# A change to a kernel

A Trainium2 kernel in raw Bass. Each change is traced through the code before it is run; then its result is given, and at the end why.

## The inputs

From the reference program:

~~~python
D_MODEL = 1024
BATCH = 1
SEQ = 256
DEPTH = 1
DEC_BATCH = 8
DEC_SEQ = 4
PAST_LEN = 1024
PAGE_SIZE = 128
MLA_HEADS = 8
MLA_NOPE = 64
MLA_ROPE = 32
MLA_V = 64
Q_LORA = 384
KV_LORA = 256
MLA_SCALE = (MLA_NOPE + MLA_ROPE) ** -0.5
DSA_HEADS = 8
DSA_KV_HEADS = 2
DSA_HEAD_DIM = 64
DSA_SCALE = DSA_HEAD_DIM ** -0.5
IDX_HEADS = 8
IDX_DIM = 64
IDX_ROPE = 32
IDX_TOPK_MAX = 256
IDX_W_SCALE = (IDX_HEADS * IDX_DIM) ** -0.5
REL_BUCKETS = 32
REL_MAX_DIST = 128
PEER_HEADS = 8
PEER_NKEYS = 128
PEER_EXPERTS = PEER_NKEYS * PEER_NKEYS
PEER_QDIM = 256
PEER_HALF = PEER_QDIM // 2
PEER_TOPK = 16
PEER_CHUNK = 256
ROPE_THETA = 10000.0
NORM_EPS = 1e-6
Q_BLOCK = 128
SPLITS = (Q_LORA, KV_LORA, MLA_ROPE, DSA_HEADS * DSA_HEAD_DIM, DSA_KV_HEADS * DSA_HEAD_DIM,
          DSA_KV_HEADS * DSA_HEAD_DIM, IDX_HEADS * IDX_DIM, IDX_DIM, IDX_HEADS)
D_IN = sum(SPLITS)
MIX_WIDTH = MLA_HEADS * MLA_V + DSA_HEADS * DSA_HEAD_DIM
kernel_name = 'hybrid_mla_dsa_peer_step'
~~~

The reference program's inputs, by name, type and shape:

~~~text
x_prompt: float32 [1, 256, 1024]
x_sample: float32 [8, 4, 1024]
cache_ckv: float32 [1, 80, 128, 256]
cache_krope: float32 [1, 80, 128, 32]
cache_k: float32 [1, 80, 128, 2, 64]
cache_v: float32 [1, 80, 128, 2, 64]
cache_kidx: float32 [1, 80, 128, 64]
page_table: int32 [8, 8]
rel_bias: float32 [32, 8]
g_attn: float32 [1, 1024]
w_in: float32 [1, 1024, 2024]
g_q: float32 [1, 384]
w_uq: float32 [1, 384, 768]
g_kv: float32 [1, 256]
w_uk: float32 [1, 256, 8, 64]
w_uv: float32 [1, 256, 8, 64]
w_out: float32 [1, 1024, 1024]
g_ffn: float32 [1, 1024]
w_pq: float32 [1, 1024, 2048]
peer_keys: float32 [1, 8, 2, 128, 128]
peer_u: float32 [1, 16384, 1024]
peer_v: float32 [1, 16384, 1024]
g_final: float32 [1024]
~~~

## The kernel

This version passes the check below. Parts that the changes do not touch are left out, as marked.

~~~python
import math
from contextlib import ExitStack
import numpy as np
import concourse.bass as bass
from concourse import mybir
F32 = mybir.dt.float32
U32 = mybir.dt.uint32
I32 = mybir.dt.int32
ALU = mybir.AluOpType
ACT = mybir.ActivationFunctionType
AX = mybir.AxisListType
DM, SEQ, NB, NT, PAST, PAGE = 1024, 256, 8, 4, 1024, 128
NPG = PAST // PAGE
# ... lines 14 to 25 left out
KEYS, EXPERTS, PTOP = 128, 128 * 128, 16
P = [128, 128, NB * NT]
# ... lines 28 to 32 left out
ZC = [512, 512, 512, DIN - 1536]
# ... lines 34 to 43 left out
SHARED = 4800
NW = 2
CW = 256
RU, RV, RD = 7, 9, 4
PAIR = 2
WIDE = 128 // PAIR
RC = 8 * PAIR
GELU_LAG, SUM_LAG, V_LAG = 3, 6, 5
W_IN, W_PQ, W_HEADS, W_PROMPT, W_INDEX, W_MID = 1, 2, 4, 5, 4, {"m": 4, "d": 2}
GB, GRP, BLK, SUB = 4, 2, 256, 4
STEPS = GRP * SUB
CHOOSE, EARLY = 2, 40
# ... lines 56 to 70 stand in the diff
    U_USE.append(U_PLACE[:n].count(U_PLACE[n]))
N_SLOTS = sum(SLOTS)
V_PLACE = [n % RV for n in range(N_SLOTS)]
V_USE = [n // RV for n in range(N_SLOTS)]
V_LAST = [n - RV for n in range(N_SLOTS)]
END_X, END_GUEST, END_ROW = N_SLOTS - 5, N_SLOTS - 4, N_SLOTS - 1
V_END = {END_X: RU, END_GUEST: RU + 1, END_ROW: U_PLACE[N_SLOTS - 7]}
for i, n in enumerate(V_END):
    V_PLACE[n], V_USE[n] = RV + i, 0
for n in (N_SLOTS - 3, N_SLOTS - 2):
# ... lines 81 to 87 stand in the diff
    ctx = ExitStack()
    with ctx:
        def sb(name, shape, dt=F32):
            return ctx.enter_context(nc.sbuf_tensor(name, shape, dt))
        def sem(name):
            return ctx.enter_context(nc.semaphore(name))
# ... lines 94 to 102 left out
        g_ffn = sb("g_ffn_sb", [128, DM])
        g_fin = sb("g_fin_sb", [128, DM])
# ... lines 105 to 115 left out
        more_u = sb("more_u", [128, DM])
# ... lines 117 to 128 left out
        page_sb = small[0:1, 128:128 + NB * NPG].bitcast(I32)
# ... lines 130 to 142 left out
        kr_2 = sb("kr_2", [128, BLK])
# ... lines 144 to 154 stand in the diff
        qp_t = [qb_t, qn_t]
        shared = sb("shared", [128, SHARED])
        used = [0]
        def carve(base, at, parts, *shape):
            n = int(np.prod(shape))
# ... lines 160 to 211 left out
        sc = region("sc", 128, 4, KEYS)
# ... lines 213 to 235 left out
        junk = [z[:, 0:DM], shared[:, 0:DM], shared[0:32, 2 * DM:3 * DM]]
        x_root = [small[0:128, 5 + t:6 + t] for t in range(3)]
        x_in_sb = [x[0], x[1], shared[0:32, DM:2 * DM]]
# ... lines 239 to 242 left out
        acc = ctx.enter_context(nc.psum_tensor("acc", [128, DM], F32))
        xr_even = ctx.enter_context(nc.psum_tensor("xr_even", [128, DM], F32))
        xr = [xr_even[:, :], xr_odd[:, :]]
# ... lines 246 to 256 left out
        def ready(eng, name):
            n = turn[name]
            eng.wait_ge(bank_full[n % NRING], n // NRING + 1)
            return banks[n % NRING]
        def drained(ins, name):
            ins.then_inc(bank_free[turn[name] % NRING], 1)
        def read_done(eng, name):
            n = turn[name]
            eng.wait_ge(bank_free[n % NRING], n // NRING + 1)
        class Signal:
# ... lines 267 to 269 left out
            def send(self, ins, step):
                self.sent += 1
                assert self.at[step] == self.sent, (self.at, step)
                ins.then_inc(self.sem, self.unit)
            def wait(self, eng, step):
                eng.wait_ge(self.sem, self.at[step] * self.unit)
        tiles = [0, 1, 2]
# ... lines 277 to 287 left out
        x_in = [sem(f"x{t}_in") for t in tiles]
# ... lines 289 to 297 stand in the diff
        kv_in = [sem(f"kv_pages{i}_in") for i in range(4)]
# ... lines 299 to 301 left out
        x_root_ready = Signal("x_root_ready", tiles)
        cq_ready = Signal("cq_ready", tiles)
# ... lines 304 to 316 left out
        wexp_ready = Signal("wexp_ready", [0])
# ... lines 318 to 324 stand in the diff
        first_pair_scored = sem("first_two_heads_of_a_quad_scored")
# ... lines 326 to 328 left out
        chain_v, chain_a = sem("vector_chain"), sem("scalar_chain")
# ... lines 330 to 348 left out
        u_in = [sem(f"u{i}_in") for i in range(RU + 2)]
        v_in = [sem(f"v{i}_in") for i in range(RV + len(V_END))]
        dots_done = sem("dots_done")
        spread_done, sums_done = sem("spread_weights_of_quads_done"), sem("sums_of_quads_done")
        bias_s_in = sem("sample_bias_in")
        y_ready = Signal("y_ready", tiles)
        y_square = Signal("square_sums_of_sample_y_ready", [2])
        handovers = {}
        class Experts:
# ... lines 358 to 383 stand in the diff
        V = nc.vector
# ... lines 385 to 387 left out
        def tr(o, i):
            return T.transpose(o, i, ident[0:i.shape[0], 0:i.shape[0]])
        @block.tensor
        def _(pe):
# ... lines 392 to 409 left out
            def next_tiles_z(c, first, end):
                w, o = lodged(pe, "in", c), acc[:, 512 * (c % 2):512 * (c % 2) + ZC[c]]
                if first == 0 and c > 1:
                    z1_kept_done.wait(pe, c - 2)
                for k in range(first, end):
                    i = mm(o, xt_in[1][:, k, :], w[:, k, 0:ZC[c]], k == 0, k == 7)
                if end == 8:
                    z1_done.send(i, c)
            def z_product_of_sample(c):
                w, b = lodged(pe, "in", c), take(pe, ("z2", c))
                for k in range(8):
                    for q in range(4):
                        m = min(128, ZC[c] - 128 * q)
                        i = mm(b[32 * q:32 * q + 32, 0:m], xt_in[2][:, k, :], w[:, k, 128 * q:128 * q + m], k == 0, k == 7)
                full(i, ("z2", c))
            def sum_slot(t, n):
# ... lines 426 to 428 left out
                if u == BASE[t] // PAIR:
                    if t:
                        y_ready.wait(pe, t - 1)
# ... lines 432 to 452 left out
            experts = Experts("PE", sum_slot, SUM_LAG)
            share = experts.share
            def first_turn(c):
                read_done(pe, ("wo", c, 0))
                b = take(pe, ("x2", 0, c))
# ... lines 458 to 460 left out
                full(i, ("x2", 0, c))
# ... lines 462 to 468 stand in the diff
                    full(i, (what, t, c))
            def chunk_wait(key):
                n = CHUNKS.index(key)
                pe.wait_ge(w_in_slot[place(n)], chunk_count(n))
                return wslots[place(n)]
            def heads_part(t):
# ... lines 475 to 496 left out
                b = take(pe, ("qb", t))
                for r in range(HR):
                    i = tr(b[:, r * n:(r + 1) * n], qb_pairs[0:n, r * 128:(r + 1) * 128])
# ... lines 500 to 507 stand in the diff
                b = take(pe, ("qn", t))
# ... lines 509 to 645 left out
            def sample():
# ... lines 647 to 663 left out
                def transposed(kind, e):
                    if kind == "m":
                        pe.wait_ge(lat_in[e % 3], 32 * (e // 3 + 1) * 2 * GB)
# ... lines 667 to 673 left out
                def logits(kind, e):
                    g, last = e // SUB, e % SUB == SUB - 1
# ... lines 676 to 690 left out
                    else:
                        pe.wait_ge(kv_in[e % 4], 16 * (e // 4 + 1) * 2 * GB)
# ... lines 693 to 708 left out
                def attend(kind, e):
                    last = e % SUB == SUB - 1
# ... lines 711 to 805 left out
            def first_query_product():
                pe.wait_ge(first_pq_in, 32)
                pe.wait_ge(keys_in, 16)
                for h, part in enumerate("ab"):
                    b = take(pe, ("pq", part, 0))
                    for q in range(2):
                        for k in range(8):
                            i = mm(b[:, q * 128:(q + 1) * 128], first_pq[h][:, k, q * 128:(q + 1) * 128], xt[0][:, k, :], k == 0, k == 7)
                    full(i, ("pq", part, 0))
                    next_tiles_z(1, 4 + h, 5 + h)
                    read_done(pe, ("pq", part, 0))
                    b = take(pe, ("sc", part, 0))
                    for q in range(2):
                        i = mm(b[:, q * 128:(q + 1) * 128], qp_t[0][:, 2 * h + q, :], keys_t[:, 2 * h + q, :])
                    full(i, ("sc", part, 0))
            def query_product(c, t):
                n = P[t]
                b = take(pe, ("pq", c, t))
                for half in range(2 if t == 2 else 0):
                    w = chunk_wait((t, "pq", 2 * c + half))
                    for k in range(8):
                        i = blocks_of_sample(b, half, xt[t][:, k, :], w[:, k, :], k)
                    if half == 0:
                        w_even_used.send(i, (t, "pq", 2 * c))
                        share(W_PQ)
                for q in range(4 if t < 2 else 0):
                    w = lodged(pe, "pq", c)[:, q // 2, :, :] if t == 0 else chunk_wait((t, "pq", 2 * c + q // 2))
                    j = q % 2
                    for k in range(8):
                        i = mm(b[:, q * n:(q + 1) * n], w[:, k, j * 128:(j + 1) * 128], xt[t][:, k, 0:n], k == 0, k == 7)
                    if t and q == 1:
                        w_even_used.send(i, (t, "pq", 2 * c))
                        share(W_PQ)
                full(i, ("pq", c, t))
                if t:
                    share(W_PQ)
                read_done(pe, ("pq", c, t))
                if t == 2:
                    b = take(pe, ("pqt", c, t))
                    full(tr(b[:, 0:128], q_pre[c % 2]), ("pqt", c, t))
                    read_done(pe, ("pqt", c, t))
                if t == 2:
                    quad = ("sc", c // 2, t)
                    b = banks[turn[quad] % NRING] if c % 2 else take(pe, quad)
                    for half in range(2):
                        for j in range(2):
                            g = 32 * (2 * (c % 2) + j)
                            i = mm(b[g:g + 32, half * 128:(half + 1) * 128], qp_t[c % 2][:, 2 * j + half, 0:n],
                                   keys_t[:, 4 * c + 2 * j + half, :])
                    if c % 2:
                        full(i, quad)
                    else:
                        i.then_inc(first_pair_scored, 1)
                    return
                b = take(pe, ("sc", c, t))
                for j in range(4):
                    i = mm(b[0:n, j * 128:(j + 1) * 128], qp_t[c % 2][:, j, 0:n], keys_t[:, 4 * c + j, :])
                full(i, ("sc", c, t))
            pe.wait_ge(first_in, FIRST_IN)
            pe.wait_ge(x_in[0], 16)
# ... lines 866 to 868 left out
            for c in range(4):
                z_product(0, c)
                if c in (1, 2):
                    pe.wait_ge(x_in[c], 16)
# ... lines 873 to 878 left out
            for t in tiles:
# ... lines 880 to 890 left out
                if t == 0:
# ... lines 892 to 894 left out
                    next_tiles_z(1, 2, 3)
# ... lines 896 to 929 stand in the diff
                i = mm(b[32 * q:32 * q + 32, 0:1], sel32, small[:, 12:13])
            full(i, ("ysum",))
        @block.scalar
        def _(act):
            def copy(name, o, i, last=True, scale=1.0):
# ... lines 935 to 946 left out
            def keep_z2(c):
                b, last = ready(act, ("z2", c)), ZC[c] - 384
                copy(None, z2_kept[c][0:96, :], b[0:96, 0:128], False, x_root[2][0:96, :])
                copy(("z2", c), z2_kept[c][96:128, 0:last], b[96:128, 0:last], scale=x_root[2][96:128, :])
            def gelu_slot(t, n):
# ... lines 952 to 955 left out
                act.wait_ge(dots_done, n + 1)
# ... lines 957 to 967 left out
            experts = Experts("Activation", gelu_slot, GELU_LAG)
# ... lines 969 to 973 left out
            def y_root(t):
                n = P[t]
                a = small[0:n, 12:13]
                if t == 2:
                    A.activation(small[:, 14:15], eps, ACT.Sqrt)
# ... lines 979 to 985 stand in the diff
                    b = ready(act, ("ysum",))
                    root_ready.send(A.activation(a, b[:, 0:1], ACT.Sqrt, bias=eps, scale=1.0 / DM), ("y", t))
                    return
                link(A, A.activation(junk, acc[0:n, :], ACT.Square, accum_out=a))
                root_ready.send(A.activation(a, a, ACT.Sqrt, bias=eps[0:n, :], scale=1.0 / DM), ("y", t))
            def split(a, m, n):
                return a.rearrange("p (a b) -> p a b", a=m)[:, :, 0:n]
            def x_evac(what, t):
                o = xt[t]
                for c in range(2):
                    b = ready(act, (what, t, c))
                    copy((what, t, c), o[:, 4 * c:4 * c + 4, :], split(b[:, 0:4 * P[t]], 4, P[t]))
# ... lines 998 to 1004 left out
            def heads_part(t):
# ... lines 1006 to 1017 left out
                copy(None, kk_t[:, r0:r0 + n], b[0:QKD, 256:256 + n], False)
# ... lines 1019 to 1027 stand in the diff
                copy(("qn", t), qn_t[:, :, 0:n], split(b[:, 0:4 * n], 4, n))
                for c in range(2):
                    b = ready(act, ("qq", t, c))
                    if t < 2:
                        copy(("qq", t, c), qq_t[:, 4 * c:4 * c + 4, 0:n], split(b[0:QKD, 0:4 * n], 4, n))
# ... lines 1033 to 1050 left out
            def prompt(t):
# ... lines 1052 to 1081 left out
                def values():
                    b = ready(act, ("uv", t))
                    copy(("uv", t), mix_t[t][:, 0:4, :], b[:, :].rearrange("p (a b) -> p a b", b=128))
# ... lines 1085 to 1113 left out
            def sample():
# ... lines 1115 to 1139 left out
                def outputs(kind, e):
                    k = ready(act, (kind + "spt", e))
                    last = e % SUB == SUB - 1
# ... lines 1143 to 1159 left out
                for kind in "md":
# ... lines 1161 to 1163 left out
                    for e in range(STEPS):
# ... lines 1165 to 1176 left out
                        share(W_MID[kind])
                    factors(kind, 1)
# ... lines 1179 to 1185 stand in the diff
                g = gt[:, h:h + m, :]
                act.wait_ge(gate_sub, CHOSEN[t] + p + 1)
                A.activation(g, g, ACT.Exp, scale=1.0 if t else small[:, 4:5]).then_inc(gate_exp, 1)
            def queries(c, t):
                name = ("pq", c, t)
                b = ready(act, name)
                if t == 2:
                    copy(name, q_pre[c % 2], b[:, 0:128])
                    name = ("pqt", c, t)
                    b = ready(act, name)
                if c > 1 and t == 2:
                    if c == 2:
                        act.wait_ge(first_pair_scored, 1)
                    else:
                        ready(act, ("sc", 0, t))
                elif c > 1:
                    ready(act, ("sc", c - 2 if t or c > 2 else "b", t))
                copy(name, qp_t[c % 2][:, :, 0:P[t]], split(b[:, 0:4 * P[t]], 4, P[t]))
# ... lines 1204 to 1218 left out
            for t in tiles:
# ... lines 1220 to 1228 left out
                if t:
                    for c in range(4):
                        share(W_IN)
                if t == 0:
                    act.wait_ge(consts_in, CONSTS_IN)
                    b = ready(act, ("x2", 0, 1))
                    for k in range(4):
# ... lines 1236 to 1258 stand in the diff
                        copy(("pq", part, 0), qp_t[0][:, 2 * h:2 * h + 2, :], split(b[:, 0:256], 2, 128))
                    gate_exps(t, 0)
# ... lines 1261 to 1266 left out
                    for c in range(4):
# ... lines 1268 to 1272 left out
                        if c == 1:
                            queries(3, t)
                        experts.advance(CHOOSE)
# ... lines 1276 to 1286 stand in the diff
                k, j = n % RC, n % PAIR if t < 2 else 0
                u = u_ring[U_PLACE[n]]
                dve.wait_ge(u_in[U_PLACE[n]], (U_USE[n] + 1) * 16)
                V.tensor_tensor_reduce(out=u, in0=u, in1=xr[j], scale=1.0, scalar=0.0,
                                       op0=ALU.mult, op1=ALU.add, accum_out=dots[:, k:k + 1]).then_inc(dots_done, 1)
            def replicate(t, slots):
                if t:
                    dve.wait_ge(dots_done, BASE[t])
# ... lines 1295 to 1301 stand in the diff
            def mean_square(src, width, col, junk):
                n = src.shape[0]
                a = small[0:n, col:col + 1]
                link(V, V.tensor_tensor_reduce(out=junk, in0=src, in1=src, scale=1.0, scalar=0.0, op0=ALU.mult,
                                               op1=ALU.add, accum_out=a))
                return V.tensor_scalar(a, a, 1.0 / width, EPS, ALU.mult, ALU.add)
            def norm(src, gain, o, col):
                a = small[0:src.shape[0], col:col + 1]
                return V.scalar_tensor_tensor(out=o, in0=src, scalar=a, in1=gain, op0=ALU.mult, op1=ALU.mult)
            def rms(src, gain, o, step, sig, t):
                square_ready.send(mean_square(src, DM, 4, o), step)
                root_ready.wait(dve, step)
                a = small[0:src.shape[0], 4:5]
                link(V, V.reciprocal(a, a))
                sig.send(norm(src, gain, o, 4), t)
                sig.wait(dve, t)
# ... lines 1318 to 1328 left out
            def finish(t):
                root_ready.wait(dve, ("y", t))
                a = small[:, 12:13]
# ... lines 1332 to 1342 stand in the diff
                if t == 0:
# ... lines 1344 to 1361 left out
                for r in range(HR):
                    i = V.tensor_copy(free(qb_pairs[0:n, r * 128:r * 128 + 1], (64, 2), (1, 64)),
                                      free(zt[0:n, O_QB + r * HD:O_QB + r * HD + 1], (HR * HD, 2), (1, HD)))
                    if r == HR - 1:
# ... lines 1366 to 1374 stand in the diff
                for i in range(3):
                    share(W_HEADS)
# ... lines 1377 to 1386 left out
            def prompt(t):
# ... lines 1388 to 1390 left out
                first = mask
                for g in range(HG[t]):
                    read_done(dve, ("idx", t, g))
                    for j in range(hp):
# ... lines 1395 to 1397 left out
                        first = iscore[:, 0:nk]
# ... lines 1399 to 1404 left out
                def best(r):
                    src = iwork[:, 0:nk] if r else iscore[:, 0:nk]
# ... lines 1407 to 1459 left out
                for n in range(2 * HG[t] + 1 if t else 0):
# ... lines 1461 to 1471 left out
                    share(W_PROMPT)
            def sample():
                wexp_ready.send(V.tensor_tensor(free(wexp[:, 0, 0:1], (32, NB), (NT, NH), (1, NT)),
                                                free(small[0:32, 16:17], (0, NB), (1, NH), (0, NT)),
                                                free(rep[:, 0, 0:1], (32, NB), (NT, NH), (1, NT)), ALU.mult), 0)
# ... lines 1477 to 1482 stand in the diff
                                    free(qb_t[q, 0, 0:1], (NT, NB), (128, HR), (1, NT)), DSA_SCALE, None, ALU.mult)
# ... lines 1484 to 1486 left out
                for q in range(GB):
# ... lines 1488 to 1492 left out
                    drained(V.tensor_scalar(relu_s[g], k[:, :], 0.0, wcol[:, g:g + 1], ALU.max, ALU.mult), ("is", b, g))
# ... lines 1494 to 1576 left out
            def top16(score, work, values, index, last=None):
# ... lines 1578 to 1584 left out
                if last:
                    drained(i, last)
# ... lines 1587 to 1595 left out
            def best_keys(t, h0, m, name):
                n, b = 128, ready(dve, name)
                top16([b[0:n, j * 128:(j + 1) * 128] for j in range(2 * m)], [sc[0:n, j, :] for j in range(2 * m)],
                      [sv[0:n, 2 * h0 + j, :] for j in range(2 * m)], [si_u[0:n, 2 * h0 + j, :] for j in range(2 * m)], name)
            def choose(t, p, pause):
# ... lines 1601 to 1653 left out
            def x_turned(t):
                for c in range(2):
                    b = ready(dve, ("x", t, c))
                    drained(V.tensor_tensor(xt_in[t][:, 4 * c:4 * c + 4, :], b[:, 0:4 * P[t]].rearrange("p (a b) -> p a b", a=4),
                                            free(g_turned[:, 4 * c:4 * c + 1], (1, 4), (0, P[t])), ALU.mult), ("x", t, c))
            dve.wait_ge(first_in, FIRST_IN)
            for t in tiles:
                n = P[t]
                dve.wait_ge(x_in[t], 16)
# ... lines 1663 to 1674 left out
            for t in tiles:
# ... lines 1676 to 1681 left out
                    prompt(t)
# ... lines 1683 to 1689 stand in the diff
                    for q in range(4 if t == 2 else 1):
# ... lines 1691 to 1693 left out
                    drained(i, ("wo", c, t))
                    share(W_IN)
                for c in range(2):
                    read_done(dve, ("wo", c, t))
                if t == 0:
# ... lines 1699 to 1718 stand in the diff
                        dve.wait_ge(z1_out, 16)
                        replicate(0, [1])
                        best_keys(t, 0, 1, ("sc", "a", 0))
                        ready(dve, ("pq", "b", 0))
                        choose(t, 0, lambda: None)
# ... lines 1724 to 1739 stand in the diff
            read_done(pool, ("bias", 2))
# ... lines 1741 to 1748 left out
            def fetch_v(n):
# ... lines 1750 to 1754 left out
                if n == END_X:
                    pool.wait_ge(sums_done, BASE[2] // PAIR + 1)
                elif n in V_END:
                    pool.wait_ge(dots_done, max(m for m in range(N_SLOTS) if U_PLACE[m] == V_END[n]) + 1)
                elif n >= RV:
                    pool.wait_ge(sums_done, V_LAST[n] // PAIR + 1)
# ... lines 1761 to 1764 left out
            for t in tiles:
                for j in range(SLOTS[t]):
# ... lines 1767 to 1769 left out
                    if n in (2, 6):
                        ready(pool, ("pq", {2: 1, 6: 2}[n], 0))
                    if n == U_GUESTS[0][0]:
# ... lines 1773 to 1778 stand in the diff
                        out=u_ring[U_PLACE[n]], out_offset=None, in_=inp["peer_u"],
                        in_offset=bass.IndirectOffsetOnAxis(ap=eid[t][:, j:j + 1], axis=0)).then_inc(u_in[U_PLACE[n]], 16)
                    if n >= V_LAG:
                        fetch_v(n - V_LAG)
            for n in range(BASE[2] + SLOTS[2] - V_LAG, BASE[2] + SLOTS[2]):
                fetch_v(n)
        @block.sync
        def _(sp):
            def load(o, i, s):
                sp.dma_start(o, i).then_inc(s, 16)
            def bcast(src, n):
                return bass.AP(src.tensor, src.offset, [[0, 128], [1, n]])
            sp.dma_start(x[0][:, :], inp["x_prompt"][0, 0:128, :]).then_inc(x_in[0], 16)
# ... lines 1792 to 1809 left out
            def chunk(n):
                t, w, c = CHUNKS[n]
                load(wslots[place(n)].rearrange("p k c -> p (k c)"), inp["w_" + w][c, :, :], w_in_slot[place(n)])
            def chunk_used(n):
                t, w, c = CHUNKS[n]
                if c % 2 == 0:
                    w_even_used.wait(sp, CHUNKS[n])
# ... lines 1817 to 1831 stand in the diff
                for name, src in (("ckv", ckv_nat[0:n, t, :]), ("kr", kk[0:n, IDX:QKD]), ("k", zt[0:n, O_KB:O_KB + 128]),
                                  ("v", zt[0:n, O_VB:O_VB + 128]), ("ki", kk[0:n, 0:IDX])):
                    o = out[name + "_p"][t * 128:(t + 1) * 128, :] if t < 2 else out[name + "_s"]
                    sp.dma_start(o, src).then_inc(stored_z, 16)
            def page(table, pg, o, arrived):
                sp.dma_start(o, table[bass.ds(pg, 1), :, :].rearrange("a p c -> p (a c)")).then_inc(arrived, 16)
            def page_id(at):
                return sp.value_load(page_sb[0:1, at], min_val=0, max_val=inp["cache_kv"].shape[0] - 1)
# ... lines 1840 to 1852 left out
            def step_pages(kind, e, ids=None):
                for q in range(GB):
                    for p in range(2):
                        pg = ids[2 * q + p] if ids else page_of[q * NPG + e % SUB * 2 + p]
                        if kind == "m":
                            page(inp["cache_ckv"], pg, nat_c[e % 3][:, q, p, :], lat_in[e % 3])
                            page(inp["cache_krope"], pg, kr_t[e % 3][32 * q:32 * q + 32, p * PAGE:(p + 1) * PAGE], lat_in[e % 3])
                        else:
                            page(inp["cache_kv"], pg, nat_c[(3, 2, 0, 1)[e % 4]][:, q, p, :], kv_in[e % 4])
# ... lines 1862 to 1870 stand in the diff
            lodge_columns("in", 1)
            load(x[1][:, :], inp["x_prompt"][0, 128:256, :], x_in[1])
            load(x_in_sb[2], inp["x_sample"].rearrange("b t d -> (b t) d"), x_in[2])
# ... lines 1874 to 1913 left out
            ready(sp, ("pq", 3, 0))
            chunks(1, "out", 0, 2)
            store_rows(1)
            ready(sp, ("uv", 1))
# ... lines 1918 to 1936 stand in the diff
                sp.dma_start(bias_s[h * NT:(h + 1) * NT, 0:PAST + NT],
# ... lines 1938 to 1941 left out
            for e in range(SUB, STEPS):
# ... lines 1943 to 1948 stand in the diff
                    sp.wait_ge(stored_z, 240)
                    sp.wait_ge(queries_ready, 1)
                elif e < 4:
                    ready(sp, ("mso", STEPS - 4 + e))
                else:
                    ready(sp, ("dso", e - 4))
                step_pages("d", e, ids)
            for c in range(3):
# ... lines 1957 to 1963 stand in the diff
                     bass.AP(inp["g_final"].tensor, inp["g_final"].offset + 256 * q, [[0, 32], [1, 256]]), g_fin_in)
            output(2)
            sp.wait_ge(y_out, 16 * 6)
            sp.wait_ge(stored_z, 240)
def shape_constants():
# ... lines 1969 to 1984 left out
    qb, qt, gr = q // 32, q % NT, np.arange(GRP)
# ... lines 1986 to 2037 left out
def kernel(**inputs):
# ... lines 2039 to 2041 left out
    arrays, inp, cst, out = {}, {}, {}, {}
    laid = laid_out(inputs)
    for name in INPUTS:
        a = np.ascontiguousarray(laid[name])
        arrays[f"in_{name}"] = a
        inp[name] = nc.dram_tensor(f"in_{name}", a.shape, mybir.dt.from_np(a.dtype), kind="ExternalInput").ap()
    inp["peer_u"], inp["peer_v"] = (inp[n].rearrange("l e d -> (l e) d") for n in ("peer_u", "peer_v"))
    for name, a in shape_constants().items():
        arrays[f"const_{name}"] = a
        cst[name] = nc.dram_tensor(f"const_{name}", a.shape, F32, kind="ExternalInput").ap()
    for name, shape in OUTPUTS.items():
# ... lines 2053 to 2061 left out
~~~

## The check

Each version is built for the chip and then run in the instruction-level simulator with its race detector on. The run must end, and the outputs must be finite and agree with the reference within bounds. A version can fail by a data race, a semaphore race, a deadlock, NaN or inf, wrong values, a read of memory that it has not written, or a refusal by the build. The simulator fills memory that was never written with NaN and refuses most reads of bytes that still belong to an earlier tile.

## Change 1, to the kernel above

~~~diff
--- before.py
+++ after.py
@@ -56,15 +56,17 @@
 PRELOADED = 4
 SLOTS = [128, 128, 32]
 BASE = [sum(SLOTS[:t]) for t in range(3)]
-FRONT = 5 * W_IN + 4 * W_HEADS + 8 * W_PQ + 16 * CHOOSE
-SHARES = [16 * CHOOSE, FRONT + 12 + 9 * W_PROMPT, FRONT - 8 * CHOOSE + 3 * W_INDEX + 2 * STEPS * sum(W_MID.values())]
+FRONT = 5 * W_IN + 4 * W_HEADS
+SHARES = [16 * CHOOSE, FRONT + 12 + 9 * W_PROMPT, FRONT + 3 * W_INDEX + 2 * STEPS * sum(W_MID.values()),
+          8 * W_PQ + 16 * CHOOSE, 8 * W_PQ + 8 * CHOOSE]
 PARTS = [[(0, 1), (1, 1), (2, 2), (4, 2), (6, 2)], [(2 * c, 2) for c in range(4)], [(0, 1), (1, 1)]]
 STARTS = [[16 * h for h, _ in p] for p in PARTS]
 CHOSEN = [sum(len(p) for p in PARTS[:t]) for t in range(3)]
-U_GUESTS = [(24, 118), (144, sum(SLOTS) - 1)]
+KEPT_FROM, KEPT_TO = 50, 138
+U_GUESTS = [(24, 84), (144, sum(SLOTS) - 1)]
 U_PLACE, U_LAST, U_USE = [], [], []
 for n in range(sum(SLOTS)):
-    places = [*range(RU), *(RU + i for i, (a, b) in enumerate(U_GUESTS) if a <= n <= b)]
+    places = [*(p for p in range(RU) if p != 1 or not KEPT_FROM <= n < KEPT_TO), *(RU + i for i, (a, b) in enumerate(U_GUESTS) if a <= n <= b)]
     last = {p: max([m for m in range(n) if U_PLACE[m] == p], default=-1) for p in places}
     U_PLACE.append(min(places, key=lambda p: (last[p], p)))
     U_LAST.append(last[U_PLACE[n]])
@@ -81,7 +83,9 @@
     V_LAST[n] = n - RV - 2
     V_PLACE[n], V_USE[n] = V_LAST[n] % RV, V_LAST[n] // RV + 1
 STAIR = 16 + 15 * 8
-FIRST_SLOT = [0, EARLY, 128, 256]
+FIRST_SLOT = [0, EARLY, 66, 114, 128, 144]
+U_AGAIN = min(n for n in range(KEPT_TO, N_SLOTS) if U_PLACE[n] == 1)
+U_KEPT = max(n for n in range(KEPT_FROM) if U_PLACE[n] == 1)
 def free(ap, *dims):
     return bass.AP(ap.tensor, ap.offset, [list(ap.ap[0])] + [list(d) for d in dims])
 def build(nc, inp, cst, out, scr_b, scr_d, scr_s, scr_z1, scr_z2):
@@ -144,11 +148,11 @@
         xt_f = sb("xt", [128, 1024])
         xt = [xt_f[:, 0:8 * P[t]].rearrange("p (k n) -> p k n", k=8) for t in range(3)]
         mix_f = sb("mix_t", [128, 1024])
-        xn2 = mix_f
         mix_t = [mix_f[:, 0:8 * P[t]].rearrange("p (k n) -> p k n", k=8) for t in range(3)]
         ql_f = sb("ql_t", [128, 2048])
         ql_t = ql_f[:, :].rearrange("p (c h n) -> p c h n", c=2, h=NH)
         qq_t = sb("qq_t", [QKD, NH, 128])
+        xn2 = [mix_f, more_u, qq_t[0:32, :, :].rearrange("p h n -> p (h n)")]
         qn_t = sb("qn_t", [128, HR, 128])
         qb_t = sb("qb_t", [128, HR, 128])
         cq_t = qn_t[:, 0:3, :]
@@ -289,9 +293,10 @@
         y_out = sem("y_stored")
         w_in_slot = [sem(f"w_slot{i}_in") for i in range(4)]
         wslots = [f.rearrange("p (k c) -> p k c", k=8) for f in (wflat[:, 0:2048], wflat[:, 2048:4096], zflat[:, :], ql_f[:, :])]
+        yn = mix_f
         PLACES = {(1, "out"): (0, 1, 2, 3), (1, "pq"): (0, 1, 2, 0, 1, 2, 0, 1),
                   (2, "out"): (0, 1, 2, 3), (2, "pq"): (0, 1, 2, 0, 1, 2, 0, 1)}
-        CHUNKS = [(t, w, c) for t in (1, 2) for w, n in (("out", 4), ("pq", 8)) for c in range(n)]
+        CHUNKS = [(t, w, c) for w, n in (("out", 4), ("pq", 8)) for t in (1, 2) for c in range(n)]
         page_ids_in = sem("page_ids_in")
         idx_in = [sem(f"index_pages{b}_in") for b in range(2)]
         lat_in = [sem(f"latent_pages{i}_in") for i in range(3)]
@@ -318,7 +323,7 @@
         sel_ready = Signal("sel_ready", tiles)
         w_even_used = Signal("w_even_used", [c for c in CHUNKS if c[2] % 2 == 0])
         xn2_ready = Signal("xn2_ready", tiles)
-        ROOTS = [("x", 0), ("x", 1), ("x", 2), ("z", 0), ("h", 0), ("z", 1), ("h", 1), ("z", 2), ("y", 0), ("h", 2), ("y", 1),
+        ROOTS = [("x", 0), ("x", 1), ("x", 2), ("z", 0), ("h", 0), ("z", 1), ("h", 1), ("z", 2), ("h", 2), ("y", 0), ("y", 1),
                  ("y", 2)]
         square_ready = Signal("mean_square_ready", [r for r in ROOTS if r[0] != "y"])
         root_ready = Signal("root_ready", ROOTS)
@@ -358,26 +363,24 @@
             def __init__(self, name, slot, lag):
                 self.slot, self.lag, self.done, self.n = slot, lag, 0, 0
                 self.log = handovers[name] = []
-            def front(self, t):
-                self.t, self.weight = t, 0
+            def front(self, stage):
+                self.stage, self.weight = stage, 0
             def share(self, w):
-                if self.t:
+                if self.stage:
                     self.advance(w)
+            def due(self):
+                first, end = FIRST_SLOT[self.stage:self.stage + 2]
+                return first + (end - first) * self.weight // SHARES[self.stage]
             def advance(self, w):
                 self.weight += w
-                self.log.append((self.t, w))
-                assert self.weight <= SHARES[self.t], (self.t, self.weight)
-                first, end = FIRST_SLOT[self.t:self.t + 2]
-                until = first + (end - first) * self.weight // SHARES[self.t] - self.lag
+                self.log.append((self.stage, w))
+                assert self.weight <= SHARES[self.stage], (self.stage, self.weight)
+                self.rest(self.due() - self.lag)
+            def closer(self, lag):
+                self.rest(self.due() - lag)
+            def rest(self, until):
                 while self.n < until:
-                    self.slot(max(self.t - 1, 0), self.n)
-                    self.n += 1
-            def closer(self, lag):
-                first, end = FIRST_SLOT[self.t:self.t + 2]
-                self.rest(self.t - 1, first + (end - first) * self.weight // SHARES[self.t] - lag - BASE[self.t - 1])
-            def rest(self, t, slots=None):
-                while self.n < BASE[t] + (slots or SLOTS[t]):
-                    self.slot(t, self.n)
+                    self.slot(max(t for t in tiles if BASE[t] <= self.n), self.n)
                     self.n += 1
         block = ctx.enter_context(nc.Block())
         T = nc.tensor
@@ -462,7 +465,7 @@
             def transpose_x(t, what):
                 for c in range(2):
                     b = take(pe, (what, t, c))
-                    src = x_in_sb[t] if what == "x" else xn2
+                    src = x_in_sb[t] if what == "x" else xn2[t]
                     for j in range(4):
                         k = 4 * c + j
                         i = tr(b[:, j * P[t]:(j + 1) * P[t]], src[0:P[t], k * 128:(k + 1) * 128])
@@ -500,8 +503,6 @@
                 full(i, ("qb", t))
                 share(W_HEADS)
                 share(W_HEADS)
-                if t == 2:
-                    experts.rest(1, 4)
                 if t == 0:
                     next_tiles_z(0, 1, 3)
                 qrope_ready.wait(pe, t)
@@ -896,34 +897,36 @@
                     first_turn(0)
                     next_tiles_z(1, 3, 4)
                     read_done(pe, ("x2", 0, 0))
-                else:
-                    experts.closer(4)
-                    xn2_ready.wait(pe, t)
-                    transpose_x(t, "x2")
-                    share(W_IN)
-                read_done(pe, ("x2", t, 1))
-                for c in range(4):
-                    if t == 0 and c == 0:
-                        first_query_product()
-                        next_tiles_z(1, 6, 8)
-                        for q in (2, 3):
-                            z_product_of_sample(q)
-                    else:
-                        query_product(c, t)
-                    if t == 1 or t == 2 and c % 2:
-                        for i in range(4):
-                            share(CHOOSE)
-                    elif t == 0 and c == 2:
-                        next_tiles_z(2, 0, 8)
-                        next_tiles_z(3, 0, 8)
-                        for i in range(6):
-                            experts.advance(CHOOSE)
-                if t == 0:
+                    read_done(pe, ("x2", 0, 1))
+                    first_query_product()
+                    next_tiles_z(1, 6, 8)
+                    for q in (2, 3):
+                        z_product_of_sample(q)
+                    for c in range(1, 4):
+                        query_product(c, 0)
+                        if c == 2:
+                            next_tiles_z(2, 0, 8)
+                            next_tiles_z(3, 0, 8)
+                            for i in range(6):
+                                experts.advance(CHOOSE)
                     for i in range(10):
                         experts.advance(CHOOSE)
                 else:
-                    experts.rest(t - 1)
-            experts.rest(2)
+                    share(W_IN)
+            for t in (1, 2):
+                experts.front(t + 2)
+                experts.closer(4)
+                xn2_ready.wait(pe, t)
+                transpose_x(t, "x2")
+                read_done(pe, ("x2", t, 1))
+                for c in range(4):
+                    query_product(c, t)
+                    if t == 1 or c % 2:
+                        for i in range(4):
+                            share(CHOOSE)
+                if t == 1:
+                    experts.rest(BASE[1])
+            experts.rest(N_SLOTS)
             y_square.wait(pe, 2)
             b = take(pe, ("ysum",))
             for q in range(4):
@@ -979,7 +982,7 @@
                 act.wait_ge(sums_done, (BASE[t] + SLOTS[t]) // PAIR)
                 if t:
                     y_ready.wait(act, t - 1)
-                junk = shared[0:n, 2560:2560 + DM] if t else xn2[0:n, :]
+                junk = shared[0:n, 2560:2560 + DM]
                 if t == 2:
                     a = small[:, 12:13]
                     y_square.send(A.activation(shared[:, 2560:2816], acc[:, 0:256], ACT.Square, accum_out=a), 2)
@@ -1019,9 +1022,6 @@
                 copy(("kv", t), kb_t[:, r0:r0 + n], b[:, 384:384 + n])
                 b = ready(act, ("qb", t))
                 copy(("qb", t), qb_t[:, :, 0:n], split(b[:, 0:4 * n], 4, n))
-                if t == 2:
-                    y_root(0)
-                    experts.rest(1, 4)
                 share(W_HEADS)
                 share(W_HEADS)
                 b = ready(act, ("qn", t))
@@ -1179,7 +1179,6 @@
                     folded(kind, 1)
                     if kind == "m":
                         k = ready(act, ("uv", 2))
-                        act.wait_ge(y_out, 16)
                         copy(("uv", 2), mix_t[2][:, 0:4, :], split(k[:, 0:128], 4, 32))
             def gate_exps(t, p):
                 h, m = PARTS[t][p]
@@ -1236,23 +1235,7 @@
                         copy(("x2", 0, 1), xt[0][:, 4 + k, :], b[:, 128 * k:128 * k + 128], k == 3, g_ffn_turned[:, 4 + k:5 + k])
                 root(("h", t))
                 if t:
-                    x_evac("x2", t)
-                if t:
                     share(W_IN)
-                    for c in range(4):
-                        share(W_PQ)
-                        queries(c, t)
-                        share(W_PQ)
-                        if t == 2 and c % 2 == 0:
-                            continue
-                        share(CHOOSE)
-                        share(CHOOSE)
-                        gate_exps(t, c // t)
-                        share(CHOOSE)
-                        share(CHOOSE)
-                    experts.rest(t - 1)
-                    if t == 2:
-                        y_root(1)
                 else:
                     for h, part in enumerate("ab"):
                         b = ready(act, ("pq", part, 0))
@@ -1276,11 +1259,31 @@
                         experts.advance(CHOOSE)
                         if c == 0:
                             keep_z1(3)
-            experts.rest(2)
+            for t in (1, 2):
+                experts.front(t + 2)
+                x_evac("x2", t)
+                for c in range(4):
+                    share(W_PQ)
+                    queries(c, t)
+                    share(W_PQ)
+                    if t == 2 and c % 2 == 0:
+                        continue
+                    share(CHOOSE)
+                    share(CHOOSE)
+                    gate_exps(t, c // t)
+                    share(CHOOSE)
+                    share(CHOOSE)
+                if t == 1:
+                    experts.rest(BASE[1])
+                    y_root(0)
+                    experts.rest(BASE[1] + 4)
+            experts.rest(BASE[2])
+            y_root(1)
+            experts.rest(N_SLOTS)
             y_root(2)
             y_ready.wait(act, 2)
             for q in (2, 3):
-                act.dma_start(out["y_s"][:, 256 * q:256 * q + 256], xn2[32 * q:32 * q + 32, 0:256]).then_inc(y_out, 16)
+                act.dma_start(out["y_s"][:, 256 * q:256 * q + 256], yn[32 * q:32 * q + 32, 0:256]).then_inc(y_out, 16)
         @block.vector
         def _(dve):
             def dot_slot(t, n):
@@ -1295,7 +1298,7 @@
                 m = WIDE if t < 2 else 32
                 for j in slots:
                     for q in range(128 // m):
-                        i = V.tensor_copy(xr[j][m * q:m * q + m, :], xn2[m * j:m * j + m, :])
+                        i = V.tensor_copy(xr[j][m * q:m * q + m, :], xn2[t][m * j:m * j + m, :])
                 link(V, i)
             experts = Experts("DVE", dot_slot, 0)
             share = experts.share
@@ -1332,11 +1335,13 @@
                 link(V, V.reciprocal(a, a))
                 if t == 0:
                     dve.wait_ge(g_fin_in, 16)
+                if t == 1:
+                    dve.wait_ge(y_out, 16)
                 if t == 2:
                     dve.wait_ge(g_fin_in, 16 * 5)
                     dve.wait_ge(y_out, 32)
                 w = DM if t < 2 else 256
-                y_ready.send(norm(acc[:, 0:w], g_fin[:, 0:w], xn2[:, 0:w], 12), t)
+                y_ready.send(norm(acc[:, 0:w], g_fin[:, 0:w], yn[:, 0:w], 12), t)
                 y_ready.wait(dve, t)
             def post(t):
                 n, zt = P[t], zs[t]
@@ -1366,9 +1371,6 @@
                         post_ready.send(i, t)
                 link(V, rope(t, zt[0:n, O_QI:O_QI + 1], NH, IDX, qq[0:n, 0, 0:1], QKD))
                 link(V, V.tensor_copy(qq[0:n, :, 32:IDX], free(zt[0:n, O_QI + 32:O_QI + 33], (IDX, NH), (1, 32))))
-                if t == 2:
-                    finish(0)
-                    experts.rest(1, 10)
                 share(W_HEADS)
                 read_done(dve, ("q", t, 1))
                 qrope_ready.send(rope(t, q_rope[0:n, 0:1], NH, ROPE, qq[0:n, 0, IDX:IDX + 1], QKD), t)
@@ -1477,6 +1479,7 @@
                 V.memset(q_idx_s[:, :, :], 0.0)
                 V.memset(q_rope_s[:, :, :], 0.0)
                 link(V, V.memset(qblk[:, :, :], 0.0))
+                read_done(dve, ("qb", 2))
                 for g2 in range(KG):
                     q = slice(g2 * 64, g2 * 64 + 64)
                     V.tensor_scalar(free(qblk[q, 0, g2 * 16:g2 * 16 + 1], (32, NB), (NT, HR), (1, NT)),
@@ -1683,7 +1686,6 @@
                 else:
                     sample()
                     dve.wait_ge(x_in[2], 32)
-                    dve.wait_ge(y_out, 16)
                 for c in (0, 1) if t else (1, 0):
                     share(W_IN)
                     b = ready(dve, ("wo", c, t))
@@ -1699,20 +1701,12 @@
                     b = ready(dve, ("x2", 0, 0))
                     drained(V.tensor_tensor(xt[0][:, 0:4, :], b[:, :].rearrange("p (a b) -> p a b", a=4),
                                             free(g_ffn_turned[:, 0:1], (1, 4), (0, 128)), ALU.mult), ("x2", 0, 0))
-                rms(x[t][0:n, :], g_ffn[0:n, :], xn2[0:n, :], ("h", t), xn2_ready, t)
+                if t == 1:
+                    dve.wait_ge(dots_done, U_KEPT + 1)
+                rms(x[t][0:n, :], g_ffn[0:n, :], xn2[t][0:n, :], ("h", t), xn2_ready, t)
                 share(W_IN)
-                for c in range(4):
-                    share(W_PQ)
-                    share(W_PQ)
-                    if t == 2 and c % 2 == 0:
-                        continue
-                    if t == 2:
-                        best_keys(t, c // 2, 1, ("sc", c // 2, t))
-                        choose(t, c // 2, lambda: share(CHOOSE))
-                    elif t == 1:
-                        best_keys(t, 2 * c, 2, ("sc", c, t))
-                        choose(t, c, lambda: share(CHOOSE))
-                    elif c:
+                for c in range(0 if t else 4):
+                    if c:
                         best_keys(t, 2 * c, 2, ("sc", c, t))
                         choose(t, c + 1, lambda: experts.advance(CHOOSE))
                     else:
@@ -1724,16 +1718,31 @@
                         replicate(0, [0])
                         best_keys(t, 1, 1, ("sc", "b", 0))
                         choose(t, 1, lambda: experts.advance(CHOOSE))
-                if t:
-                    experts.rest(t - 1)
-                    replicate(t, range(PAIR if t < 2 else 1))
-                    experts.rest(t, 6)
-                    if t == 2:
-                        finish(1)
-            experts.rest(2)
+            for t in (1, 2):
+                experts.front(t + 2)
+                for c in range(4):
+                    share(W_PQ)
+                    share(W_PQ)
+                    if t == 1:
+                        best_keys(t, 2 * c, 2, ("sc", c, t))
+                        choose(t, c, lambda: share(CHOOSE))
+                    elif c % 2:
+                        best_keys(t, c // 2, 1, ("sc", c // 2, t))
+                        choose(t, c // 2, lambda: share(CHOOSE))
+                if t == 1:
+                    experts.rest(BASE[1])
+                    replicate(1, range(PAIR))
+                    experts.rest(BASE[1] + 6)
+                    finish(0)
+                    experts.rest(BASE[1] + 10)
+            experts.rest(BASE[2])
+            replicate(2, [0])
+            experts.rest(BASE[2] + 6)
+            finish(1)
+            experts.rest(N_SLOTS)
             finish(2)
             assert handovers["PE"] == handovers["Activation"] == handovers["DVE"]
-            for t in (1, 2):
+            for t in range(1, len(SHARES)):
                 assert sum(w for u, w in handovers["DVE"] if u == t) == SHARES[t], (t, sum(w for u, w in handovers["DVE"] if u == t))
         @block.gpsimd
         def _(pool):
@@ -1773,6 +1782,8 @@
                         pool.wait_ge(sums_done, 1)
                     if n == U_GUESTS[1][0]:
                         pool.wait_ge(sums_done, BASE[1] // PAIR + 1)
+                    if n == U_AGAIN:
+                        pool.wait_ge(dots_done, BASE[1] + 1)
                     if U_LAST[n] >= 0:
                         pool.wait_ge(dots_done, U_LAST[n] + 1)
                     nc.gpsimd.indirect_dma_start(
@@ -1817,15 +1828,12 @@
                 else:
                     ready(sp, ({"out": "wo", "pq": "pq"}[w], c // 2, t))
             page_of = []
-            def chunks(t, w, first, last, ids=0):
+            def chunks(t, w, first, last):
                 for c in range(first, last):
                     n = CHUNKS.index((t, w, c))
                     if w == "pq":
                         chunk_used([m for m in range(n) if place(m) == place(n)][-1])
                     chunk(n)
-                    for i in range(len(page_of), len(page_of) + ids):
-                        page_of.append(sp.value_load(page_sb[0:1, i:i + 1], min_val=0,
-                                                     max_val=inp["cache_kv"].shape[0] - 1))
             def store_rows(t):
                 n, zt = P[t], zs[t]
                 post_ready.wait(sp, t)
@@ -1862,9 +1870,9 @@
             def output(t):
                 y_ready.wait(sp, t)
                 if t < 2:
-                    sp.dma_start(out["y_p"][t * 128:(t + 1) * 128, :], xn2[:, :]).then_inc(y_out, 16)
+                    sp.dma_start(out["y_p"][t * 128:(t + 1) * 128, :], yn[:, :]).then_inc(y_out, 16)
                 for q in range(0 if t < 2 else 2):
-                    sp.dma_start(out["y_s"][:, 256 * q:256 * q + 256], xn2[32 * q:32 * q + 32, 0:256]).then_inc(y_out, 16)
+                    sp.dma_start(out["y_s"][:, 256 * q:256 * q + 256], yn[32 * q:32 * q + 32, 0:256]).then_inc(y_out, 16)
             load(relb, inp["rel_bias"], hot_in)
             load(hot_u, cst["hot"], hot_in)
             lodge_columns("in", 0)
@@ -1918,19 +1926,14 @@
             sp.wait_ge(stored_z, 160)
             chunks(1, "out", 2, 4)
             sp.wait_ge(page_ids_in, 16)
-            chunks(1, "pq", 0, 3, PRELOADED)
+            page_of.extend(page_id(slice(i, i + 1)) for i in range(GB * NPG))
             logits_sb.wait(sp, ("d", 1, HG[1] - 1))
             sp.wait_ge(z2_out, 16 * 16)
             sp.dma_start(zs[2], scr_z2).then_inc(z_in, 16)
-            chunks(1, "pq", 3, 8, PRELOADED)
-            ready(sp, ("pq", 2, 1))
+            ready(sp, ("wo", 1, 1))
             index_pages(0)
-            ready(sp, ("pq", 3, 1))
             index_pages(1)
             step_pages("m", 0)
-            output(0)
-            sp.wait_ge(dots_done, U_GUESTS[0][1] + 1)
-            load(x[2][0:P[2], :], inp["x_sample"].rearrange("b t d -> (b t) d"), x_in[2])
             store_rows(2)
             sp.wait_ge(scr_s_out, 16)
             for h in range(NH):
@@ -1943,6 +1946,8 @@
                 ids = step_ids(e)
                 ready(sp, ("mso", e - 3))
                 step_pages("m", e, ids)
+            sp.wait_ge(dots_done, U_GUESTS[0][1] + 1)
+            load(x[2][0:P[2], :], inp["x_sample"].rearrange("b t d -> (b t) d"), x_in[2])
             for e in range(STEPS):
                 ids = step_ids(e) if e >= SUB else None
                 if e == 0:
@@ -1957,7 +1962,9 @@
                 ready(sp, ("dso", STEPS - 3 + c))
                 chunks(2, "out", c, c + 1)
             chunks(2, "out", 3, 4)
+            chunks(1, "pq", 0, 8)
             chunks(2, "pq", 0, 8)
+            output(0)
             output(1)
             for q in range(4):
                 load(g_fin[32 * q:32 * q + 32, 0:256],
~~~

### Trace

1. Hunks in diff order.
 - Constants: `FRONT`, five `SHARES`, `KEPT_FROM/TO` = 50/138, first guest now (24, 84), and place 1 barred for 50 ≤ n < 138.
 - `FIRST_SLOT` has six entries; `U_AGAIN` and `U_KEPT` are new.
 - `xn2` becomes a list: `mix_f`, `more_u`, a [32, 1024] view of `qq_t`. `yn = mix_f`.
 - `CHUNKS` is reordered: out1, out2, pq1, pq2. `ROOTS` puts ("h",2) before ("y",0).
 - `Experts` is keyed by stage.
 - PE, ACT and DVE: query products and expert choice of tiles 1 and 2 move behind the sample attention, as stages 3 and 4. `y_root(0)` and `finish(0)` move to the end of stage 3. y_out waits are dropped in two places and one is added in `finish(1)`. `read_done(dve, ("qb", 2))` is added.
 - Pool: a wait at `U_AGAIN`.
 - SP: page ids read together, index pages after ("wo",1,1), x[2] load later, pq1 chunks and `output(0)` late.

2. Share sums. Stage 3: `8 * W_PQ + 16 * CHOOSE` = 16+32 = 48. PE gives two W_PQ per c (one at `q == 1`, one after `full`) and four CHOOSE per c, so 48. Stage 4: 16 + 16 = 32; CHOOSE only at c = 1, 3 on all three engines. FRONT = 5+16 = 21 in stages 1 and 2; PE and ACT each keep the trailing `share(W_IN)`, and DVE keeps its two in the "wo" loop plus one after `rms`. The three logs keep one order: two W_PQ, then four CHOOSE. `FIRST_SLOT[4:6]` exists for stage 4. `rest` is not logged. The asserts close.

3. Signals. ACT sends roots as z2, h2, then y0, y1, y2, which is the new `ROOTS` order. `w_even_used` lists out1, out2, pq1, pq2, and PE now runs products in that order. No assert is met.

4. Does `more_u` hold tile 1's normalised rows safely? The definition of `u_ring` is left out, so its being place 1 cannot be read; the constants are written for place 1. Before `rms(…("h",1)…)` DVE executes `dve.wait_ge(dots_done, U_KEPT + 1)` with U_KEPT < 50. Stage 1 totals 21+12+45 = 78; only the last W_IN follows `rms`, so due is 40 + 26*77//78 = 65 and dots 0..64 are issued already. No self-deadlock. Slots 50..137 never choose place 1. At 138 place 1 has the oldest use, so U_AGAIN = 138, and the Pool waits for dots_done 129. Dot 128 follows `replicate(1, …)`, whose copies are linked, and that follows choices made from PE's products of `xn2[1]`. Both readers are finished before the overwrite.

5. Is `qq_t[0:32]` free for `xn2[2]`? The printed ACT copy into `qq_t` runs only `if t < 2`, so nothing printed writes it for the sample; the lines after it are left out. Tile 1's score matmuls precede the sample's on PE, and the Trainium skill's TensorE page says matmuls complete in program order. `rms` for t = 2 follows DVE's read of ("wo",·,2). The view is 32 by 8*128 = 1024, matching DM and the transposes' `src[0:32, …]`.

6. `mix_f`. ACT drops `act.wait_ge(y_out, 16)` before writing `mix_t[2]`. Was that needed? `finish(0)` now writes `yn` only after sample and stage 3, so no y output reads `mix_f` then. `mix_t[1]` is last read by wo(1), before uv(2) on PE. Later, `finish(0)` follows ready("wo",·,2). `finish(1)` waits y_out 16, the completion of `output(0)`; `output(1)` cannot add to it early, because it waits y_ready 1. Closed.

7. U guest and x[2]. SP waits dots_done 85, then loads x[2], just after the m pages and before the d pages. Can it stall? Stage 2 totals 21+12+96 = 129 over slots 66..114. Due 85 needs 48*w//129 ≥ 19, so w = 52. Heads and index give about 24, so w = 52 falls six shares into the m phase's sixteen. It needs no d page. SP's last m page waits ("mso", 4) only. Dots 84 and below therefore come without the d pages. Closed.

8. Ring with six places (85..137). DVE dot n needs u(n). The Pool issues u(n) after v(n-6), which waits for sums of slot n-15. PE lags 6, so it is far enough on. The first tile-1 fetch, u(128), needs choice 1. PE in stage 3 sums only up to due-6 ≤ 122, and v(121) is issued after u(126), so no cycle. `rest(BASE[1])` needs v(127), after u(132), available once choice 1 has run. Closed.

9. End of stage 3. ACT: `rest(128)`, `y_root(0)` waits sums_done 64, then gelu 128..131. DVE: dots through 133, then `finish(0)` waits for that root, then dots to 137. u(137) follows v(131), which waits for sums of 122: PE's `rest(BASE[1])` gives it. PE's first tile-1 sum waits y_ready 0, given by DVE without needing PE again. In stage 4, u(143) follows v(137), needing sums_done 65; PE reaches due 136 at weight 16 (c = 1), while DVE wants dot 143 at weight 32. Closed. The dots column k = n % 16 is also safe: u(n) follows the sum of slot n-15, and so of n-16.

10. Does `y_root(0)`'s junk, `shared[0:n, 2560:3584]`, hit live data? Attention is over. DVE's tile-2 choice comes after `finish(0)`, which waits for the root. The tail of choose(1,3) after its last pause may run beside it; those lines are left out. At `y_root(1)` the earlier code had the same pause and the same columns with the tile-2 choice, so whatever choose leaves for later slots was already clear of them. That supports safety but does not prove it for t = 1.

11. SP chunks. Slot 0 carries (1,out,0), (2,out,0), (1,pq,0), (1,pq,3) and so on. `chunk_used` takes the previous chunk of the same place: for (1,pq,0) it is (2,out,0), an even one with a signal; for (1,pq,1) it waits ("wo",0,2); for (2,pq,2) it waits ("pq",2,1). Counts grow in CHUNKS order, and loads are issued in it. `output(0)` comes after pq2, whose last waits are PE's t = 2, c ≤ 2. PE gets there with y_ready 0 alone, and only `finish(1)` needs y_out. No cycle.

12. Pages. `ready(sp, ("wo", 1, 1))` covers all four out1 chunks on PE. The buffers of `index_pages` are left out; no tile-1 query chunk is in the slots any more. Page ids: GB*NPG = 32, as the old 8*PRELOADED. Closed on what is printed.

13. Removed waits in heads_part. DVE lost the ordering that `finish(0)` gave against ACT's `qb_t` copy. The new `read_done(dve, ("qb", 2))` stands just before the `qb_t` read, and `drained` is on ACT's copy, since it passes the name. `qp_t` writes for tile 1 come after the sample by PE order; for t = 2, c = 0 the product follows sc(2,1) on PE.

14. t = 0 slots now run through the sample. Their gate arrays and `eid[0]` must survive it; their placement is left out. Tile 1's had to survive the same phase before, but tile 0's is not shown.

15. No fault follows from the printed lines. The riskiest new access is `more_u` as `xn2[1]`, closed by the U_KEPT wait, the barred slots and the wait for dots_done 129. What remains open is hidden placement (steps 4, 10 and 14). The forecast is a pass.

Verdict before the run: it passes the check (chance of passing: 77 in 100).

### Result

The version passed the check. It also gave the right result on a Trainium2 chip.

## Why change 1 passed

A near version failed with a data race:

~~~text
RaceCondition: Single-core race (core 0)
READ(qb_t) without proper synchronization with prior op WRITE(qb_t) which is Activation instruction #309, but this READ is only synchronized with Activation instructions through #305.
Prior Instruction I-3796 : ACT Activation wait:S[bank3_full]>=28 out=[dt.float32@qb_t_set:[[512, 128], [128, 4], [1, 32]]] in=[dt.float32@bank3_set:[[512, 128], [1, 128]], 0, 1, 0] func=ActivationFunctionType.Copy  update:S[bank3_free]++1
[cut]
~~~

From that version to this one:

~~~diff
--- before.py
+++ after.py
@@ -1480,4 +1480,5 @@
                 V.memset(q_rope_s[:, :, :], 0.0)
                 link(V, V.memset(qblk[:, :, :], 0.0))
+                read_done(dve, ("qb", 2))
                 for g2 in range(KG):
                     q = slice(g2 * 64, g2 * 64 + 64)
~~~

The place most easily broken was the Vector read of `qb_t` in `sample()`.

In the old order, Vector's tile-2 code below `def post(t):` ran `finish(0)`, whose `root_ready.wait(dve, ("y", t))` waits for `y_root(0)`. Activation issued that right after `copy(("qb", t), qb_t[:, :, 0:n], ...)`. So Vector was ordered after the copy only by way of another tile's output work. Change 1 moves both calls behind the sample attention, and that order goes with them.

The added `read_done(dve, ("qb", 2))` restores it. It waits on `bank_free` for that bank turn, which the copy itself increments.

The near version differs only by that line. The message names the write: Activation #309, I-3796, into `qb_t`, four blocks of 32 columns, `update:S[bank3_free]++1`. The read is ordered only through #305. The reader instruction is cut; it is likely the first `qblk` scaling, `free(qb_t[q, 0, 0:1], ...)`.

The rule comes from the message: a read on one engine needs a wait that covers its producer on another engine. The Trainium skill's overview agrees that engines are parallel and need a semaphore between them. The chip gave the right result for this version; no chip run of the near version is shown.

The trace in hindsight. The forecast was right. Step 13 decided it: it named the order lost with `finish(0)` and the new wait, though it assumed the left-out `copy` helper increments the bank; the message's `bank3_free` update confirms that. Step 15 ranked `more_u` riskier.

Step 2 is false in "keeps its two in the "wo" loop": `share(W_IN)` stands twice in a two-trip loop, so four, plus one after `rms`, five.

Step 7 is false in "Heads and index give about 24": 16 + 12 is 28 and the five W_IN come later, so 52 falls on the sixth m share (28 + 6*4), the "six shares" of the step. Its conclusion stands.

Step 11 is false in "only `finish(1)` needs y_out": `finish(2)` still has `dve.wait_ge(y_out, 32)`, and SP ends with `sp.wait_ge(y_out, 16 * 6)`. Neither stands before anything that the chunk loads or `output(0)` wait for, so there is still no cycle.

Steps 4, 10, 12 and 14 rested on left-out placement; the pass settles them for the simulated run only.

To carry over. When a block is moved later on two engines, list the waits inside it and check which later reads on the old path, here `qb_t` in `sample()`, were ordered only through those waits.
